# A change to a kernel

A Trainium2 kernel in raw Bass. Each change is traced through the code before it is run; then its result is given, and at the end why.

## The inputs

From the reference program:

~~~python
D_MODEL = 2048
BATCH = 1
SEQ = 512
DEPTH = 1
DEC_BATCH = 8
DEC_SEQ = 8
PAST_LEN = 4096
PAGE_SIZE = 128
D_PLE = 256
NORM_EPS = 1e-6
M_WIDTH = D_MODEL // 2
M_HEADS = 4
M_DH = M_WIDTH // M_HEADS
M_CONV = 4
M_CHUNK = 64
A_WIDTH = D_MODEL - M_WIDTH
A_HEADS = 16
A_DH = A_WIDTH // A_HEADS
A_KV = 4
A_GROUP = A_HEADS // A_KV
CMP_STRIDE = 16
CMP_LEN = 2 * CMP_STRIDE
CMP_HID = 64
SLC_BLK = 64
SLC_TOPN = 16
WINDOW = 512
Q_BLOCK = 128
KV_WIDTH = 6 * A_KV * A_DH
IN_SIZES = (M_WIDTH, M_WIDTH, M_WIDTH, M_HEADS, M_HEADS, A_WIDTH, KV_WIDTH, 3 * A_HEADS, A_WIDTH)
D_IN = sum(IN_SIZES)
SPLIT_AT = tuple(int(v) for v in np.cumsum(IN_SIZES)[:-1])
kernel_name = "hymba_mlstm_nsa_decoder_step"
~~~

The reference program's inputs, by name, type and shape:

~~~text
x_prompt: float32 [1, 512, 2048]
x_sample: float32 [8, 8, 2048]
cache_nsa_kv: float32 [1, 320, 128, 4, 4, 64]
cache_win_kv: float32 [1, 8, 512, 2, 4, 64]
state_mlstm_C: float32 [1, 8, 4, 256, 256]
state_mlstm_n: float32 [1, 8, 4, 256]
state_mlstm_m: float32 [1, 8, 4]
state_mlstm_conv: float32 [1, 8, 3, 1024]
page_table: int32 [8, 32]
p_prompt: float32 [1, 1, 512, 256]
p_sample: float32 [1, 8, 8, 256]
norm_w: float32 [1, 2048]
w_in: float32 [1, 2048, 6712]
m_conv_w: float32 [1, 4, 1024]
m_conv_b: float32 [1, 1024]
m_wq: float32 [1, 4, 256, 256]
m_wk: float32 [1, 4, 256, 256]
m_wv: float32 [1, 4, 256, 256]
m_b_i: float32 [1, 4]
m_b_f: float32 [1, 4]
m_norm_w: float32 [1, 4, 256]
a_q_norm: float32 [1, 64]
a_k_norm: float32 [1, 3, 64]
cmp_pe: float32 [1, 2, 32, 64]
cmp_w1: float32 [1, 2, 32, 64, 64]
cmp_w2: float32 [1, 2, 64, 64]
w_out: float32 [1, 2048, 2048]
ple_proj: float32 [1, 256, 2048]
ple_norm: float32 [1, 2048]
ple_gate: float32 [1, 2048, 2048]
~~~

## The kernel

This version passes the check below. Parts that the changes do not touch are left out, as marked.

~~~python
from contextlib import ExitStack
import numpy as np
import concourse.bass as bass
from concourse import mybir
F32 = mybir.dt.float32
F32R = mybir.dt.float32r
I32 = mybir.dt.int32
ALU = mybir.AluOpType
ACT = mybir.ActivationFunctionType
AX = mybir.AxisListType.X
P = 128
D = 2048
KD = D // P
TP = 512
NB = 8
TS = 8
TSA = NB * TS
T = TP + TSA
TILES = [(t, min(P, T - t)) for t in range(0, T, P)]
D_PLE = 256
PAST = 4096
PAGE = 128
NPG = PAST // PAGE
# ... lines 24 to 26 left out
AH, AD, KV = 16, 64, 4
GRP = AH // KV
AW = 1024
SEG, CLEN = 16, 32
BLK, TOPN = 64, 16
WIN = 512
CH = 512
# ... lines 34 to 38 left out
NCMP_S = PAST // SEG - 1
NBLK = PAST // BLK + 1
C_U, C_O, C_Z, C_IF, C_Q = 0, MW, 2 * MW, 3 * MW, 3 * MW + 2 * MH
C_KV = C_Q + AW
# ... lines 43 to 48 stand in the diff
    def __call__(self, ins):
# ... lines 50 to 52 left out
class Semaphores:
# ... lines 54 to 57 left out
    def __call__(self, name):
        handle = self.stack.enter_context(self.nc.semaphore(name))
# ... lines 60 to 78 left out
    return sum(1 for kind, _ in ITEMS[:j + 1] if kind in kinds)
def project_in(nc, B, a, o):
# ... lines 81 to 83 left out
    with Semaphores(nc) as sem, ExitStack() as ctx:
        sb = lambda n, s, d=F32: ctx.enter_context(nc.sbuf_tensor(n, s, d, side="right"))
        ps = lambda n, s: ctx.enter_context(nc.psum_tensor(n, s, F32))
# ... lines 87 to 91 left out
        rows = sb("p_rows", [P, 5, P])
# ... lines 93 to 95 left out
        row_gtf, part = sb("c_row_gtf", [P, 1]), sb("c_part", [32, 1])
# ... lines 97 to 100 left out
        mm = ps("mm", [P, 3, 2, CH])
# ... lines 102 to 107 left out
        xhi_done, xlo_done, squared, added, ssq_done, rs_ready = (sem(n) for n in (
            "xhi_done", "xlo_done", "squared", "added", "ssq_done", "rs_ready"))
        whi_done, wlo_done, half_done, evac = sem("whi_done"), sem("wlo_done"), sem("half_done"), sem("evac")
        cmp_split, sq_ready, sig_ready, gated = sem("cmp_split"), sem("sq_ready"), sem("sig_ready"), sem("gated")
# ... lines 112 to 115 left out
        block = ctx.enter_context(nc.Block())
# ... lines 117 to 470 left out
        def _(pool):
            step = Chain(pool, pool_step)
            g = nc.gpsimd
            step(g.memset(B.ident[:], 0.0))
            step(g.affine_select(out=B.ident[:], in_=B.ident[:], compare_op=ALU.not_equal, fill=1.0, base=0,
                                 pattern=[[-1, P]], channel_multiplier=1))
            g.iota(row[:], pattern=[[0, 1]], base=0, channel_multiplier=1)
            g.iota(col32, pattern=[[1, 32]], base=0, channel_multiplier=0, allow_small_or_imprecise_dtypes=True)
            g.iota(col128, pattern=[[1, P]], base=0, channel_multiplier=0)
            g.iota(part[:], pattern=[[0, 1]], base=0, channel_multiplier=1,
                   allow_small_or_imprecise_dtypes=True).then_inc(iotas, 1)
            step(g.memset(B.causal[:], 0.0))
            step(g.affine_select(out=B.causal[:], in_=B.causal[:], compare_op=ALU.is_ge, fill=NEG, base=0,
                                 pattern=[[-1, P]], channel_multiplier=1))
            step(g.memset(B.cmpmask[:], 0.0))
            g.affine_select(out=B.cmpmask[:], in_=B.cmpmask[:], compare_op=ALU.is_ge, fill=NEG, base=-(CLEN - 1),
                            pattern=[[P, 4], [-SEG, 32]], channel_multiplier=1).then_inc(ident_ready, 1)
            g.memset(B.upad[:, :, 0:CONV - 1], 0.0)
            pool.wait_ge(small_in, 16 * SMALL)
            g.tensor_copy(B.upad[:, :, PADW:].rearrange("p f (b x) -> p f b x", x=SPAD)[:, :, :, 0:CONV - 1], hist[:]).then_inc(padded, 1)
# ... lines 491 to 503 left out
def mlstm_heads(nc, B, a, o):
# ... lines 505 to 508 left out
    with Semaphores(nc) as sem, ExitStack() as ctx:
        sb = lambda n, s, d=F32, side=None: ctx.enter_context(nc.sbuf_tensor(n, s, d, side=side))
        ps = lambda n, s: ctx.enter_context(nc.psum_tensor(n, s, F32))
# ... lines 512 to 541 left out
        sg_in, stored = sem("m_sg_in"), sem("m_stored")
# ... lines 543 to 551 left out
        block = ctx.enter_context(nc.Block())
# ... lines 553 to 866 left out
        def _(dve):
# ... lines 868 to 943 left out
            v.tensor_scalar(B.grow[0:64, :], B.grow[0:64, :], B.bif[0:64, 0:1], None, ALU.add).then_inc(biased, 1)
# ... lines 945 to 970 left out
            for h in range(MH):
# ... lines 972 to 976 left out
                memories(h)
# ... lines 978 to 983 stand in the diff
        sb = lambda n, s, d=F32: ctx.enter_context(nc.sbuf_tensor(n, s, d))
        ps = lambda n, s: ctx.enter_context(nc.psum_tensor(n, s, F32))
        cpe = sb("cp_pe", [P, 2, 2, 8])
        first, second = sb("cp_first", [P, 4 * 32]), sb("cp_second", [P, 4 * 32])
        hid, gate = sb("cp_hid", [P, 4 * NC]), sb("cp_gate", [P, 4 * NC])
        hidg = sb("cp_hidg", [P, KV, NC])
# ... lines 990 to 995 stand in the diff
        bias_ready, dve_step, act_step = sem("cp_bias_ready"), sem("cp_dve"), sem("cp_act")
        block = ctx.enter_context(nc.Block())
        @block.sync
# ... lines 999 to 1004 stand in the diff
            pe.wait_ge(loaded, 32)
            for c in range(2):
                for i in range(16):
                    x, k = i // 8, i % 8
                    last = nc.tensor.matmul(pbias[64 * c:64 * c + 64, :], B.cw1[:, c, k, 64 * x:64 * x + 64], cpe[:, c, x, k:k + 1],
                                            start=i == 0, stop=i == 15)
            last.then_inc(biased, 1)
            for c in range(2):
                for k in range(8):
# ... lines 1014 to 1019 stand in the diff
            for j in range(GRP):
                for g in range(KV):
# ... lines 1022 to 1027 stand in the diff
            last.then_inc(t_done, 1)
        @block.scalar
        def _(act):
            s_ = nc.scalar
            step = Chain(act, act_step)
            act.wait_ge(biased, 1)
            s_.activation(B.hbias[:], pbias[:], ACT.Copy)
            s_.activation(B.hbias_neg[:], pbias[:], ACT.Copy, scale=-1.0).then_inc(bias_ready, 1)
            act.wait_ge(bias_ready, 1)
            for c in range(2):
                act.wait_ge(hid_done, c + 1)
                s_.activation(first[64 * c:64 * c + 64, :], ph[0:64, c, 0:P], ACT.Copy)
# ... lines 1040 to 1050 stand in the diff
            step = Chain(dve, dve_step)
            step(v.memset(B.vblk[:].rearrange("p g a d -> p (g a d)"), 0.0))
            dve.wait_ge(split, 2)
            v.tensor_tensor(hid[:], first[:, 0:4 * NC], second[:, 4:4 * NC + 4], ALU.add).then_inc(summed_up, 1)
            dve.wait_ge(exp_done, 1)
            step(v.tensor_scalar(gate[:], gate[:], 1.0, None, ALU.add))
            step(v.reciprocal(gate[:], gate[:]))
            v.scalar_tensor_tensor(hidg[:].rearrange("p g n -> p n g"), hid[:].rearrange("p (n g) -> p n g", g=KV), B.hbias[:, 0:1],
                                   gate[:].rearrange("p (n g) -> p n g", g=KV), ALU.add, ALU.mult).then_inc(hid_ready, 1)
            dve.wait_ge(kv_done, 1)
            for j in range(GRP):
                v.tensor_copy(B.vblk[32 * j:32 * j + NC, :, j, :], pv[32 * j:32 * j + NC, :].rearrange("p (g d) -> p g d", g=KV))
            kn = kf[0:NC]
            step(v.tensor_copy(kn, pk[0:NC, :].rearrange("p (g d) -> p g d", g=KV)))
            step(v.tensor_tensor(sq[0:NC], kn, kn, ALU.mult))
            v.tensor_reduce(ms[0:NC, :], sq[0:NC], AX, ALU.add).then_inc(ms_ready, 1)
# ... lines 1067 to 1078 stand in the diff
        pc, pcT = sb("a_pc", [P, KV, 4 * GRP, 32]), sb("a_pcT", [P, KV, TP])
# ... lines 1080 to 1088 stand in the diff
            "a_s", "a_max", "a_prob", "a_recip", "a_scaled", "a_t"))
        t_copied, o_done, out_ready = sem("a_copied"), sem("a_o"), sem("a_out")
        dve_step = sem("a_dve")
        block = ctx.enter_context(nc.Block())
# ... lines 1093 to 1117 stand in the diff
            def scores(d):
# ... lines 1119 to 1124 left out
                for g2 in range(2):
                    half = slice(64 * g2, 64 * g2 + 64)
# ... lines 1127 to 1142 left out
            def values(k):
# ... lines 1144 to 1159 stand in the diff
                for qt in range(4):
                    for j in range(GRP):
                        for g2 in range(2):
                            half = slice(64 * g2, 64 * g2 + 64)
                            c0 = (qt * GRP + j) * 32
                            last = mm(pS[:, gp, g2, c0:c0 + NC], B.qT[half, gp * GRP + j, qt * P:(qt + 1) * P],
                                      B.kcT[half, gp, 0:NC], start=True, stop=True)
                last.then_inc(cs_done, 1)
# ... lines 1168 to 1173 stand in the diff
                for qt in range(4):
                    last = tp(pT[:, g % 2, qt * P:(qt + 1) * P],
                              pc[:, g, qt * GRP:(qt + 1) * GRP, :].rearrange("p h n -> p (h n)"), B.ident[:])
                last.then_inc(ct_done, 1)
# ... lines 1178 to 1183 stand in the diff
            values(ND // 4 - 1)
        @block.scalar
        def _(act):
            s_ = nc.scalar
            def copied(d):
                f, y, qt = duos[d]
                k = d // 4
                act.wait_ge(t_done, d + 1)
                if qt == 0 and k >= 2:
                    act.wait_ge(o_done, k - 1)
                s_.activation(probT[:, k % 2, :, 0:qt + 1, qt * P:(qt + 1) * P],
                              pT[:, :, 0:(qt + 1) * P].rearrange("p x (t q) -> p x t q", q=P), ACT.Copy).then_inc(t_copied, 1)
            for g in range(KV):
                act.wait_ge(cm_ready, g + 1)
                s_.activation(pc[:, g, :, 0:NC], pc[:, g, :, 0:NC], ACT.Exp).then_inc(c_exp, 1)
# ... lines 1199 to 1204 stand in the diff
                if d >= 2:
                    act.wait_ge(t_done, d - 1)
                for g2 in range(2):
                    s_.activation(prob[:, d % 2, g2, 0:(qt + 1) * P], pS[:, d % 2, g2, 0:(qt + 1) * P], ACT.Exp, bias=nmx[:, d, g2:g2 + 1],
# ... lines 1209 to 1215 stand in the diff
            step = Chain(dve, dve_step)
            def compressed(g):
                pos = pc[:, g, :, 0:NC]
                dve.wait_ge(cs_done, g // 2 + 1)
                v.tensor_tensor(pc[:, g, :, :].rearrange("p (t h) n -> p t h n", h=GRP)[:, :, :, 0:NC],
                                pS[:, g // 2, g % 2, :].rearrange("p (t h n) -> p t h n", t=4, h=GRP)[:, :, :, 0:NC],
                                B.cmpmask[:, :, 0:NC].unsqueeze(2).to_broadcast([P, 4, GRP, NC]), ALU.add).then_inc(cs_read, 1)
# ... lines 1223 to 1238 left out
            def maximum(d):
                f, y, qt = duos[d]
                dve.wait_ge(s_done, d + 1)
                v.tensor_reduce(nmx[:, d, :], pS[:, d % 2, :, 0:(qt + 1) * P], AX, ALU.max, negate=True).then_inc(max_ready, 1)
            def scale(d):
                f, y, qt = duos[d]
                dve.wait_ge(recip, d + 1)
                for g2 in range(2):
                    g, j = head(f, g2)
                    col = (1 + y) * AH + g * GRP + j
                    p = prob[:, d % 2, g2, 0:(qt + 1) * P]
# ... lines 1250 to 1259 stand in the diff
            for g in range(KV):
                compressed_prob(g)
            maximum(0)
            for d in range(ND):
                invert(d)
                if d + 1 < ND:
                    maximum(d + 1)
# ... lines 1267 to 1283 stand in the diff
        probT = sb("s_probT", [P, 2, 4, P])
        pgp, imp, top = sb("s_pgp", [32, 264]), sb("s_imp", [32, 72]), sb("s_top", [32, 2, 8])
        bias = sb("s_bias", [P, NBLK])
# ... lines 1287 to 1289 left out
        az = sb("s_az", [P, 8, TSA])
        pw, pc = SC[:, 0:WIN + TSA], SC[:, 1024:1024 + NC]
        pcT = SC[:, 1280:1536].rearrange("p (n r) -> p n r", r=P)
        pwT = SC[:, 2048:2048 + 5 * P].rearrange("p (n r) -> p n r", r=P)
        csq = SC[:, 3072:3584]
# ... lines 1295 to 1305 stand in the diff
            "s_ws", "s_wm", "s_wprob", "s_wt", "s_wtr", "s_wo"))
        cs_done, cm_ready, c_exp, c_prob, ct_done, ct_ready, co_done = (sem(n) for n in (
            "s_cs", "s_cm", "s_cexp", "s_cprob", "s_ct", "s_ctr", "s_co"))
# ... lines 1309 to 1316 stand in the diff
        def load_kv(eng, b, q):
# ... lines 1318 to 1380 stand in the diff
                for nt in range(2):
# ... lines 1382 to 1384 left out
                last.then_inc(kv_done, 1)
            def keys_turned(b):
                pe.wait_ge(kcn_ready, b + 1)
# ... lines 1388 to 1391 left out
                last.then_inc(kt_done, 1)
            def window_scores(b):
                pe.wait_ge(wnd_in, 16 * (b + 1))
# ... lines 1395 to 1402 left out
            def compressed_scores(b):
                pe.wait_ge(kcT_ready, b + 1)
# ... lines 1405 to 1407 left out
            def compressed_turned(b):
                pe.wait_ge(c_prob, b + 1)
                pe.wait_ge(kc_copied, 2 * b + 2)
# ... lines 1411 to 1464 left out
            def values(b, q):
# ... lines 1466 to 1468 left out
                for i in range(4 if q < NQ else 1):
                    for g in range(KV):
                        rows, own = slice(32 * g, 32 * g + 32), half(g % 2)
# ... lines 1472 to 1485 left out
            pe.wait_ge(mine_ready, 1)
# ... lines 1487 to 1522 stand in the diff
                    if j >= 1:
                        values(b, j - 1)
            gather(NB - 1)
        @block.scalar
# ... lines 1527 to 1552 stand in the diff
            for b in range(NB):
# ... lines 1554 to 1556 left out
                s_.activation(pw[:, WIN:WIN + TSA], pO[:, 1, 256:256 + TSA], ACT.Exp, bias=mx[:, 13:14],
                              accum_out=rs[:, 14:15]).then_inc(w_prob, 1)
# ... lines 1559 to 1565 stand in the diff
                        n = min(P, NC - nt * P)
                        src = pT[0:n, nt, :].rearrange("p (g x) -> p g x", g=KV)[:, :, what * AD:(what + 1) * AD]
                        last = s_.activation(dst[0:n, nt, :].rearrange("p (g d) -> p g d", g=KV), src, ACT.Copy)
                    last.then_inc(kc_copied, 1)
# ... lines 1570 to 1576 stand in the diff
                act.wait_ge(cm_ready, b + 1)
                s_.activation(pc, pS[:, 0, 0:NC], ACT.Exp, bias=mx[:, 12:13], accum_out=rs[:, 12:13]).then_inc(c_exp, 1)
                act.wait_ge(ct_done, b + 1)
                for nt in range(2):
                    n = min(P, NC - nt * P)
                    last = s_.activation(pcT[0:n, nt, :], pT[0:n, 0, nt * P:(nt + 1) * P], ACT.Copy)
                last.then_inc(ct_ready, 1)
# ... lines 1584 to 1594 stand in the diff
                if c < NB:
                    act.wait_ge(pv_done, PARTS * b + 4)
                    load_kv(act, c, 1)
            act.wait_ge(B.win_kept, 16 * NB)
        @block.vector
# ... lines 1600 to 1616 stand in the diff
                dve.wait_ge(xa_done, b + 1)
                x = az[:, :, b * TS:(b + 1) * TS]
                v.tensor_tensor(x, x, pO[:, 0, 256:320].rearrange("p (f t) -> p f t", t=TS), ALU.mult).then_inc(out_ready, 1)
# ... lines 1620 to 1637 left out
            for g in range(KV):
                rows = slice(32 * g, 32 * g + 32)
                v.memset(diag[rows, half(g % 2)], 1.0)
                last = v.tensor_copy(pick[rows, 32 * (g // 2):32 * (g // 2) + 32], B.ident[rows, rows])
# ... lines 1642 to 1648 stand in the diff
            dve.wait_ge(az_in, 16)
            for b in range(NB):
# ... lines 1651 to 1659 left out
                dve.wait_ge(kc_copied, 2 * b + 1)
                step(v.tensor_tensor(csq, kcn[:].rearrange("p n c -> p (n c)"), kcn[:].rearrange("p n c -> p (n c)"), ALU.mult))
                v.tensor_reduce(kcms[:], csq.rearrange("p (x d) -> p x d", d=AD), AX, ALU.add).then_inc(ms_ready, 1)
                dve.wait_ge(rstd_ready, b + 1)
                k3 = kcn[:].rearrange("p n (g d) -> p (n g) d", d=AD)
                v.tensor_tensor(k3, k3, kcms[:].unsqueeze(2).to_broadcast([P, 2 * KV, AD]), ALU.mult).then_inc(kcn_ready, 1)
# ... lines 1666 to 1670 left out
                v.tensor_reduce(mx[:, 12:13], pS[:, 0, 0:NC], AX, ALU.max, negate=True).then_inc(cm_ready, 1)
# ... lines 1672 to 1675 left out
                v.tensor_copy(pgp[:, 1:1 + NC], pT[0:32, 1, 0:NC]).then_inc(pg_read, 1)
# ... lines 1677 to 1691 left out
                v.tensor_scalar(bias[:], pT[:, 1, 0:NBLK], NEG, None, ALU.mult).then_inc(bias_read, 1)
# ... lines 1693 to 1704 left out
                for j in range(PARTS):
# ... lines 1706 to 1708 left out
                    if j < NQ:
                        last = v.tensor_copy(probT[:, j % 2], pT[:, j % 2, :].rearrange("p (n r) -> p n r", r=P))
# ... lines 1711 to 1718 stand in the diff
                step(v.reciprocal(col[:, 1:2], col[:, 1:2]))
                step(v.tensor_tensor(col[:, 1:2], col[:, 1:2], gcol[:, 1, b:b + 1], ALU.mult))
                dve.wait_ge(pv_done, PARTS * (b + 1))
                for g in range(KV):
                    rows, own = slice(32 * g, 32 * g + 32), half(g % 2)
# ... lines 1724 to 1727 left out
        def _(pool):
            step = Chain(pool, pool_step)
            g = nc.gpsimd
            step(g.memset(mine[:], 1.0))
            step(g.affine_select(out=mine[:], in_=mine[:], compare_op=ALU.is_ge, fill=0.0, base=0, pattern=[[-TS, NB]], channel_multiplier=1))
            g.affine_select(out=mine[:], in_=mine[:], compare_op=ALU.is_ge, fill=0.0, base=TS - 1, pattern=[[TS, NB]],
                            channel_multiplier=-1).then_inc(mine_ready, 1)
def load_pages(eng, ptab, pages, dst, part, first, begin, end, sem):
    numbers = [eng.value_load(ptab[0:1, first + i:first + i + 1], min_val=0, max_val=pages.shape[0] - 1) for i in range(begin, end)]
    for i, page in zip(range(begin, end), numbers):
        eng.dma_start(dst[:, i, :], pages[bass.ds(page, 1), :, part * CH:(part + 1) * CH].rearrange("x p c -> p (x c)")).then_inc(sem, 16)
def project_out(nc, B, a, o):
    HALF, WCH = T // 2, 2 * P
    NC = D // WCH
    halves = [slice(0, HALF), slice(HALF, T)]
    with Semaphores(nc) as sem, ExitStack() as ctx:
        sb = lambda n, s, d=F32: ctx.enter_context(nc.sbuf_tensor(n, s, d))
        ps = lambda n, s: ctx.enter_context(nc.psum_tensor(n, s, F32))
# ... lines 1746 to 1750 left out
        sq, total, rstd, gate = sb("o_sq", [P, T]), sb("o_sumsq", [P, T]), sb("o_rstd", [P, T]), sb("o_gate", [P, 2, T])
        mm, pp, tr = ps("o_mm", [P, 2, 2, CH]), ps("o_pp", [P, 2, CH]), ps("o_tr", [P, 2, CH])
# ... lines 1753 to 1755 left out
        whi_done, wlo_done, mm_done, added = sem("o_whi_done"), sem("o_wlo_done"), sem("o_mm_done"), sem("o_added")
        squared, summed, ssq_done, rstd_ready = sem("o_squared"), sem("o_summed"), sem("o_ssq_done"), sem("o_rstd_ready")
        hhi_done, hlo_done = sem("o_hhi_done"), sem("o_hlo_done")
        scaled, gate_ready, y_ready, stored = sem("o_scaled"), sem("o_gate_ready"), sem("o_y_ready"), sem("o_stored")
        act_step, dve_step = sem("o_act"), sem("o_dve")
        block = ctx.enter_context(nc.Block())
# ... lines 1762 to 1901 left out
        def _(pool):
            for j in range(KD):
                pool.wait_ge(squared, j + 1)
                if j == 0:
                    nc.gpsimd.tensor_copy(total[:], sq[:]).then_inc(summed, 1)
                else:
                    pool.wait_ge(summed, j)
                    nc.gpsimd.tensor_tensor(total[:], total[:], sq[:], ALU.add).then_inc(summed, 1)
def slot_outs(units, slot, outdma, u, nstg):
    return sum(1 for v in outdma if v <= u and slot[v] % nstg == slot[u] % nstg)
def step_kernel(nc, a, o):
    ctx = ExitStack()
    with ctx:
        B = Buffers()
        sb = lambda n, s, d=F32: ctx.enter_context(nc.sbuf_tensor(n, s, d))
        B.ident = sb("ident", [P, P])
        B.ones = sb("ones", [P, P])
        B.eps = sb("eps", [P, 1])
        B.plenw = sb("plenw", [P, KD])
        mixers = ctx.enter_context(ExitStack())
        mix = lambda n, s, d=F32: mixers.enter_context(nc.sbuf_tensor(n, s, d))
        B.fold = mix("fold", [P, 32])
        B.unfold = mix("unfold", [32, P])
        B.winmask = mix("winmask", [P, TS])
        B.row_tf = mix("row_tf", [P, 1])
        B.col8 = mix("col8", [P, TS])
        B.normw = mix("normw", [P, KD])
        B.convw = mix("convw", [P, 8, CONV])
        B.convb = mix("convb", [P, 8])
        B.qnw = mix("qnw", [P, 1])
        B.knwc = mix("knwc", [P, 3])
        B.knw = mix("knw", [P, 3 * AD])
        B.cw2 = mix("cw2", [P, AD])
        B.bif = mix("bif", [P, 1])
        B.m0 = mix("m0_row", [MH, NB])
        B.ptab = mix("ptab", [1, NB * NPG], I32)
        B.hbias, B.hbias_neg = mix("hbias", [P, 1]), mix("hbias_neg", [P, 1])
        B.qblk = mix("qblk", [P, 2, NB, 64])
        B.ksel_new = mix("ksel_new", [P, 2, TSA])
        B.kwin_new = mix("kwin_new", [P, 2, TSA])
# ... lines 1942 to 1948 stand in the diff
        B.az_dram = nc.dram_tensor("az_scratch", (8, P, T), F32, kind="Internal").ap()
        with ExitStack() as prompt:
            hold = lambda c, n, s, d=F32: c.enter_context(nc.sbuf_tensor(n, s, d))
# ... lines 1952 to 1961 left out
            with ExitStack() as mixer:
                B.upad = hold(mixer, "upad", [P, 8, PADW + NB * SPAD])
                B.grow = hold(mixer, "grow", [P, T])
                project_in(nc, B, a, o)
# ... lines 1966 to 1975 stand in the diff
        mixers.close()
        project_out(nc, B, a, o)
def lay_out(i):
# ... lines 1979 to 1986 left out
    vt = kv[:, :, 3].reshape(npool, 128, 256)
# ... lines 1988 to 2048 left out
    prompt, sample = out["state_prompt"].transpose(0, 2, 1, 3), out["state_sample"].transpose(2, 0, 3, 1, 4)
# ... lines 2050 to 2054 left out
~~~

## The check

Each version is built for the chip and then run in the instruction-level simulator with its race detector on. The run must end, and the outputs must be finite and agree with the reference within bounds. A version can fail by a data race, a semaphore race, a deadlock, NaN or inf, wrong values, a read of memory that it has not written, or a refusal by the build. The simulator fills memory that was never written with NaN and refuses most reads of bytes that still belong to an earlier tile.

## Change 1, to the kernel above

~~~diff
--- before.py
+++ after.py
@@ -43,6 +43,10 @@
 C_G = C_KV + 6 * KV * AD
 C_AZ = C_G + 3 * AH
 NGATE = 2 * MH + 3 * AH
+UP = 8
+UC = UP * PAGE // SEG * KV
+NU = NB * NPG // UP
+UNITS_EARLY = 18
 class Chain:
     def __init__(self, eng, sem, base=0):
         self.eng, self.sem, self.base, self.n = eng, sem, base, 0
@@ -978,6 +982,41 @@
                 if h + 1 < MH:
                     arguments(h + 1)
                     weighted_keys(h + 1)
+def load_unit(sp, B, a, u):
+    if u >= 2:
+        sp.wait_ge(B.h_done, 2 * (u - 1))
+    numbers = [sp.value_load(B.ptab[0:1, u * UP + i:u * UP + i + 1], min_val=0, max_val=a["pages"].shape[0] - 1) for i in range(UP)]
+    for i, page in enumerate(numbers):
+        sp.dma_start(B.comp[:, (u % 2) * UP + i, :], a["pages"][bass.ds(page, 1), :, 0:CH].rearrange("x p c -> p (x c)")).then_inc(
+            B.comp_in[u % 2], 16)
+def hidden_step(nc, pe, B, pH, step):
+    half_unit, k = divmod(step, 8)
+    u, x = divmod(half_unit, 2)
+    if k == 0:
+        if x == 0:
+            pe.wait_ge(B.comp_in[u % 2], 16 * UP * (u // 2 + 1))
+        if half_unit >= len(pH):
+            pe.wait_ge(B.h_split, half_unit + 1 - len(pH))
+    slot = (u % 2) * UP
+    last = nc.tensor.matmul(pH[half_unit % len(pH)][:], B.cw1[:, x, k, :], B.comp[:, slot:slot + UP, k * 64 + x * 32:k * 64 + x * 32 + 32],
+                            start=k == 0, stop=k == 7)
+    if k == 7:
+        last.then_inc(B.h_done, 1)
+def hidden_split(nc, act, B, pH, half_unit):
+    u, x = divmod(half_unit, 2)
+    c, q = divmod(u, NPG // UP)
+    rows = slice(64 * x, 64 * x + 64)
+    act.wait_ge(B.h_done, half_unit + 1)
+    if u >= 2:
+        act.wait_ge(B.h_sum, u - 1)
+    nc.scalar.activation(B.hid[rows, c, q * UC:(q + 1) * UC], pH[half_unit % len(pH)][0:64, :], ACT.Copy)
+    nc.scalar.activation(B.htmp[rows, u % 2, :], pH[half_unit % len(pH)][64:128, :], ACT.Copy).then_inc(B.h_split, 1)
+def hidden_added(nc, dve, B, u):
+    c, q = divmod(u, NPG // UP)
+    lost = 0 if q else KV
+    dve.wait_ge(B.h_split, 2 * u + 2)
+    x = B.hid[:, c, q * UC - KV + lost:(q + 1) * UC - KV]
+    nc.vector.tensor_tensor(x, x, B.htmp[:, u % 2, lost:UC], ALU.add).then_inc(B.h_sum, 1)
 def compress_prompt(nc, B, a):
     NC = NCMP_P
     with Semaphores(nc) as sem, ExitStack() as ctx:
@@ -990,6 +1029,7 @@
         sq, ms = sb("cp_sq", [32, KV, AD]), sb("cp_ms", [32, KV])
         kf = sb("cp_kf", [32, KV, AD])
         pbias, ph, pk, pv, pt = ps("cp_pbias", [P, 1]), ps("cp_ph", [P, 2, CH]), ps("cp_pk", [32, KV * AD]), ps("cp_pv", [P, KV * AD]), ps("cp_pt", [P, 2, 32])
+        pH = [ps(f"cp_pH{i}", [P, UC]) for i in range(2)]
         loaded, biased, hid_done, split, summed_up, exp_done, hid_ready = (sem(n) for n in (
             "cp_loaded", "cp_biased", "cp_hid_done", "cp_split", "cp_summed", "cp_exp", "cp_hid_ready"))
         kv_done, ms_ready, rstd_ready, k_ready, t_done = (sem(n) for n in ("cp_kv", "cp_ms_ready", "cp_rstd", "cp_kready", "cp_t"))
@@ -999,6 +1039,8 @@
         def _(sp):
             sp.dma_start(B.cw1[:], a["cmp_w1"]).then_inc(loaded, 16)
             sp.dma_start(cpe[:], a["cmp_pe"]).then_inc(loaded, 16)
+            load_unit(sp, B, a, 0)
+            load_unit(sp, B, a, 1)
             sp.wait_ge(loaded, 32)
         @block.tensor
         def _(pe):
@@ -1014,6 +1056,8 @@
                     last = nc.tensor.matmul(ph[:, c, 0:P], B.cw1[:, c, k, :], B.cmpin[:, :, k * 64 + c * 32:k * 64 + c * 32 + 32],
                                             start=k == 0, stop=k == 7)
                 last.then_inc(hid_done, 1)
+            for k in range(8):
+                hidden_step(nc, pe, B, pH, k)
             pe.wait_ge(hid_ready, 1)
             for g in range(KV):
                 nc.tensor.matmul(pk[0:NC, g * AD:(g + 1) * AD], hidg[0:64, g, :], B.cw2[0:64, :], start=True, stop=True)
@@ -1022,6 +1066,8 @@
                     last = nc.tensor.matmul(pv[32 * j:32 * j + NC, g * AD:(g + 1) * AD], hidg[64:128, g, :], B.cw2[64:128, :],
                                             start=True, stop=True)
             last.then_inc(kv_done, 1)
+            for k in range(8, 16):
+                hidden_step(nc, pe, B, pH, k)
             pe.wait_ge(k_ready, 1)
             for gp in range(2):
                 last = nc.tensor.transpose(pt[:, gp, 0:NC], kf[0:NC, 2 * gp:2 * gp + 2, :].rearrange("p x d -> p (x d)"), B.ident[0:NC, 0:NC])
@@ -1040,11 +1086,13 @@
                 s_.activation(second[64 * c:64 * c + 64, :], ph[64:128, c, 0:P], ACT.Copy).then_inc(split, 1)
             act.wait_ge(summed_up, 1)
             s_.activation(gate[:], hid[:], ACT.Exp, bias=B.hbias_neg[:, 0:1], scale=-1.0).then_inc(exp_done, 1)
+            hidden_split(nc, act, B, pH, 0)
             act.wait_ge(ms_ready, 1)
             step(s_.activation(ms[0:NC, :], ms[0:NC, :], ACT.Ln, bias=B.eps[0:NC, 0:1], scale=1.0 / AD))
             s_.activation(ms[0:NC, :], ms[0:NC, :], ACT.Exp, scale=-0.5).then_inc(rstd_ready, 1)
             act.wait_ge(t_done, 1)
             s_.activation(B.kcT[:, :, 0:NC], pt[:, :, 0:NC], ACT.Copy)
+            hidden_split(nc, act, B, pH, 1)
         @block.vector
         def _(dve):
             v = nc.vector
@@ -1067,12 +1115,15 @@
             dve.wait_ge(rstd_ready, 1)
             step(v.tensor_tensor(kn, kn, ms[0:NC, :].unsqueeze(2).to_broadcast([NC, KV, AD]), ALU.mult))
             v.tensor_tensor(kn, kn, B.knw[0:NC, 0:AD].unsqueeze(1).to_broadcast([NC, KV, AD]), ALU.mult).then_inc(k_ready, 1)
+            hidden_added(nc, dve, B, 0)
 def attend_prompt(nc, B, a, o):
     assert TP // BLK <= TOPN and TP <= WIN
     NC = NCMP_P
     NF = AH // 2
     duos = [(f, y, qt) for f in range(NF) for y in range(2) for qt in range(4)]
     ND = len(duos)
+    NAZ = 3
+    STEPS = 4
     with Semaphores(nc) as sem, ExitStack() as ctx:
         sb = lambda n, s, d=F32: ctx.enter_context(nc.sbuf_tensor(n, s, d))
         ps = lambda n, s: ctx.enter_context(nc.psum_tensor(n, s, F32))
@@ -1080,9 +1131,10 @@
         cmx, csum = sb("a_cmax", [P, KV, 4 * GRP]), sb("a_csum", [P, KV, 4 * GRP])
         prob, probT = sb("a_p", [P, 2, 2, TP]), sb("a_pT", [P, 2, 2, 4, TP])
         nmx, rs = sb("a_nmax", [P, ND, 2]), sb("a_rowsum", [P, ND, 2])
-        az, cat = sb("a_siluz", [P, 4, TP]), sb("a_cat", [P, 2, TP])
-        pS, pT, pO = ps("a_pS", [P, 2, 2, CH]), ps("a_pT2", [P, 2, CH]), ps("a_pO", [P, 2, CH])
-        az_in, stored = [sem(f"a_az_in{i}") for i in range(4)], [sem("a_stored0"), sem("a_stored1")]
+        az, cat = sb("a_siluz", [P, NAZ, TP]), sb("a_cat", [P, 2, TP])
+        pS, pT, pO = ps("a_pS", [P, 2, 2, CH]), ps("a_pT2", [P, 2, CH]), ps("a_pO", [P, CH])
+        pH = [ps("a_pH", [P, UC])]
+        az_in, stored = [sem(f"a_az_in{i}") for i in range(NAZ)], [sem("a_stored0"), sem("a_stored1")]
         cs_done, cs_read, cm_ready, c_exp, c_prob, ct_done, ct_ready = (sem(n) for n in (
             "a_cs", "a_cs_read", "a_cm", "a_cexp", "a_cprob", "a_ct", "a_ct_ready"))
         s_done, max_ready, p_ready, recip, scaled, t_done = (sem(n) for n in (
@@ -1093,25 +1145,23 @@
         head = lambda f, g2: (2 * (f // GRP) + g2, f % GRP)
         @block.sync
         def _(sp):
+            for u in range(2, UNITS_EARLY + 2):
+                load_unit(sp, B, a, u)
+        @block.gpsimd
+        def _(pool):
             def gate(f):
-                if f >= 4:
-                    sp.wait_ge(out_ready, f - 3)
-                sp.dma_start(az[:, f % 4, :], B.az_dram[f, :, 0:TP]).then_inc(az_in[f % 4], 16)
-            for f in range(4):
+                if f >= NAZ:
+                    pool.wait_ge(out_ready, f - NAZ + 1)
+                pool.dma_start(az[:, f % NAZ, :], B.az_dram[f, :, 0:TP]).then_inc(az_in[f % NAZ], 16)
+            for f in range(NAZ):
                 gate(f)
             for f in range(NF):
-                first = f * (NPG // NF)
-                numbers = [sp.value_load(B.ptab[0:1, first + i:first + i + 1], min_val=0, max_val=a["pages"].shape[0] - 1)
-                           for i in range(NPG // NF)]
-                for i, page in enumerate(numbers):
-                    sp.dma_start(B.comp[:, first + i, :],
-                                 a["pages"][bass.ds(page, 1), :, 0:CH].rearrange("x p c -> p (x c)")).then_inc(B.comp0_in, 16)
-                sp.wait_ge(out_ready, f + 1)
-                sp.dma_start(B.cat_dram[8 + f, :, 0:TP], cat[:, f % 2, :]).then_inc(stored[f % 2], 16)
-                if f + 4 < NF:
-                    gate(f + 4)
+                pool.wait_ge(out_ready, f + 1)
+                pool.dma_start(B.cat_dram[8 + f, :, 0:TP], cat[:, f % 2, :]).then_inc(stored[f % 2], 16)
+                if f + NAZ < NF:
+                    gate(f + NAZ)
             for i in range(2):
-                sp.wait_ge(stored[i], 16 * NF // 2)
+                pool.wait_ge(stored[i], 16 * NF // 2)
         @block.tensor
         def _(pe):
             mm, tp = nc.tensor.matmul, nc.tensor.transpose
@@ -1144,16 +1194,16 @@
                 f, y = k // 2, k % 2
                 vt = (B.vsel, B.vwin)[y]
                 if y == 0:
-                    if f >= 2:
-                        pe.wait_ge(out_ready, f - 1)
+                    if f >= 1:
+                        pe.wait_ge(out_ready, f)
                     for g2 in range(2):
                         g, j = head(f, g2)
-                        mm(pO[64 * g2:64 * g2 + 64, f % 2, :], B.vblk[:, g, j, :], pcT[:, g, :], start=True, stop=False)
+                        mm(pO[64 * g2:64 * g2 + 64, :], B.vblk[:, g, j, :], pcT[:, g, :], start=True, stop=False)
                 pe.wait_ge(t_copied, 4 * k + 4)
                 for i in range(4):
                     for g2 in range(2):
                         g, j = head(f, g2)
-                        last = mm(pO[64 * g2:64 * g2 + 64, f % 2, i * P:TP], vt[:, i, g * AD:(g + 1) * AD],
+                        last = mm(pO[64 * g2:64 * g2 + 64, i * P:TP], vt[:, i, g * AD:(g + 1) * AD],
                                   probT[:, k % 2, g2, i, i * P:TP], start=False, stop=y == 1 and i == 3)
                 last.then_inc(o_done, 1)
             for gp in range(2):
@@ -1168,6 +1218,8 @@
             scores(0)
             scores(1)
             for g in range(KV):
+                for k in range(4):
+                    hidden_step(nc, pe, B, pH, 16 + 4 * g + k)
                 pe.wait_ge(c_prob, g + 1)
                 if g >= 2:
                     pe.wait_ge(ct_ready, g - 1)
@@ -1178,6 +1230,8 @@
             for d in range(ND):
                 if d + 2 < ND:
                     scores(d + 2)
+                for k in range(STEPS):
+                    hidden_step(nc, pe, B, pH, 32 + STEPS * d + k)
                 turned(d)
                 if d % 4 == 0 and d:
                     values(d // 4 - 1)
@@ -1199,6 +1253,8 @@
             for g in range(KV):
                 act.wait_ge(ct_done, g + 1)
                 s_.activation(pcT[:, g, :], pT[:, g % 2, :], ACT.Copy).then_inc(ct_ready, 1)
+                if g % 2:
+                    hidden_split(nc, act, B, pH, 2 + g // 2)
             for d in range(ND):
                 f, y, qt = duos[d]
                 act.wait_ge(max_ready, d + 1)
@@ -1209,7 +1265,10 @@
                                   accum_out=rs[:, d, g2:g2 + 1]).then_inc(p_ready, 1)
                 if d >= 1:
                     copied(d - 1)
+                if d >= 2 and d % 2 == 0:
+                    hidden_split(nc, act, B, pH, 4 + d // 2 - 1)
             copied(ND - 1)
+            hidden_split(nc, act, B, pH, 4 + ND // 2 - 1)
         @block.vector
         def _(dve):
             v = nc.vector
@@ -1250,10 +1309,10 @@
                     v.tensor_scalar(p, p, rs[:, d, g2:g2 + 1], B.gsig[:, qt, col:col + 1], ALU.mult, ALU.mult).then_inc(scaled, 1)
             def output(f):
                 dve.wait_ge(o_done, 2 * f + 2)
-                dve.wait_ge(az_in[f % 4], 16 * (f // 4 + 1))
+                dve.wait_ge(az_in[f % NAZ], 16 * (f // NAZ + 1))
                 if f >= 2:
                     dve.wait_ge(stored[f % 2], 16 * (f // 2))
-                v.tensor_tensor(cat[:, f % 2, :], pO[:, f % 2, :], az[:, f % 4, :], ALU.mult).then_inc(out_ready, 1)
+                v.tensor_tensor(cat[:, f % 2, :], pO[:], az[:, f % NAZ, :], ALU.mult).then_inc(out_ready, 1)
             step(v.memset(pc[:].rearrange("p g h n -> p (g h n)"), 0.0))
             for g in range(KV):
                 compressed(g)
@@ -1267,17 +1326,20 @@
                 scale(d)
                 if d % 8 == 2 and d >= 8:
                     output(d // 8 - 1)
+                if d % 4 == 1:
+                    hidden_added(nc, dve, B, 1 + d // 4)
             output(NF - 1)
+            hidden_added(nc, dve, B, 1 + ND // 4)
 def attend_samples(nc, B, a, o):
-    NC, NQ, QP, HP = NCMP_S, PAST // CH, NPG // 4, NPG // 2
+    NC, NQ, QP = NCMP_S, PAST // CH, NPG // 4
     NH, PARTS = KV * NC, NQ + 1
     with Semaphores(nc) as sem, ExitStack() as ctx:
         sb = lambda n, s, d=F32: ctx.enter_context(nc.sbuf_tensor(n, s, d))
         ps = lambda n, s: ctx.enter_context(nc.psum_tensor(n, s, F32))
-        comp, kvp = B.comp, sb("s_kv", [P, NPG, CH])
-        wnd, cw1, cw2 = sb("s_wnd", [P, 2 * 2 * WIN]), sb("cw1_sample", [P, 2, 8, P]), sb("s_cw2", [P, P])
+        kvp = sb("s_kv", [P, NPG, CH])
+        wnd, cw2 = sb("s_wnd", [P, 2 * 2 * WIN]), sb("s_cw2", [P, P])
         SC = sb("s_scores", [P, PAST + TSA])
-        first, second = sb("s_first", [P, KV * PAST // SEG]), sb("s_second", [P, KV * PAST // SEG])
+        sig = sb("s_sigmoid", [P, KV * PAST // SEG])
         hidg = sb("s_hidg", [P, KV, NC + 1])
         kcn, kcms = sb("s_kcn", [P, 2, KV * AD]), sb("s_kcms", [P, 2 * KV])
         kcT, vc = sb("s_kcT", [P, 2, 256]), sb("s_vc", [P, 2, KV * AD])
@@ -1295,11 +1357,12 @@
         turn_t, spreadg = SC[0:TSA, 0:TS], SC[0:TSA, TS:TS + 3 * P].rearrange("p (y c) -> p y c", y=3)
         chunk = lambda j: SC[:, j * CH:(j + 1) * CH] if j < NQ else SC[:, PAST:PAST + TSA]
         newmask = lambda b: B.newmask[:, b * TSA:(b + 1) * TSA]
-        gate = second[:, 0:NH]
+        gate = sig[:, 0:NH]
         half = lambda gp: slice(64 * gp, 64 * gp + 64)
-        pS, pT, pO, pH = (ps(n, [P, 2, CH]) for n in ("s_pS", "s_pT", "s_pO", "s_pH"))
-        kv_in, comp_in = [sem(f"s_kv_in{i}") for i in range(4)], [sem(f"s_comp_in{i}") for i in range(2)]
-        cw1_in, az_in, wnd_in, stored = sem("s_cw1_in"), sem("s_az_in"), sem("s_wnd_in"), sem("s_stored")
+        pS, pT, pO = (ps(n, [P, 2, CH]) for n in ("s_pS", "s_pT", "s_pO"))
+        pH = [ps(f"s_pH{i}", [P, UC]) for i in range(2)]
+        kv_in = [sem(f"s_kv_in{i}") for i in range(4)]
+        az_in, wnd_in, stored = sem("s_az_in"), sem("s_wnd_in"), sem("s_stored")
         gate_parts, mine_ready, gates_done, gates_read, consts = (sem(n) for n in (
             "s_gate_parts", "s_mine_ready", "s_gates_done", "s_gates_read", "s_consts"))
         ws_done, wm_ready, w_prob, wt_done, wt_ready, wo_done = (sem(n) for n in (
@@ -1309,8 +1372,8 @@
         pg_read, sel_mask, bias_done, bias_read = sem("s_pg"), sem("s_selmask"), sem("s_bias_done"), sem("s_bias_read")
         ss_done, sc_evac, mx_ready, p_ready, t_done, t_copied, pv_done = (sem(n) for n in (
             "s_ss", "s_sce", "s_mxr", "s_p", "s_t", "s_tc", "s_pv"))
-        h_done, h_split, hid_sum, sig_ready, hid_ready, kv_done, kc_copied, ms_ready, rstd_ready, kcn_ready, kt_done, kcT_ready = (
-            sem(n) for n in ("s_h", "s_hsplit", "s_hsum", "s_sig", "s_hid", "s_kvd", "s_kcc", "s_ms", "s_rstd", "s_kcnr", "s_kt", "s_kcTr"))
+        sig_ready, hid_ready, kv_done, kc_copied, ms_ready, rstd_ready, kcn_ready, kt_done, kcT_ready = (
+            sem(n) for n in ("s_sig", "s_hid", "s_kvd", "s_kcc", "s_ms", "s_rstd", "s_kcnr", "s_kt", "s_kcTr"))
         x_ready, xa_done, out_ready = sem("s_x"), sem("s_xa"), sem("s_outr")
         act_step, dve_step, pool_step = sem("s_act_step"), sem("s_dve_step"), sem("s_pool_step")
         block = ctx.enter_context(nc.Block())
@@ -1318,63 +1381,36 @@
             load_pages(eng, B.ptab, a["pages"], kvp, 1, b * NPG, q * QP, (q + 1) * QP, kv_in[q])
         @block.sync
         def _(sp):
-            kept = {}
-            def numbers(c, i):
-                return sp.value_load(B.ptab[0:1, c * NPG + i:c * NPG + i + 1], min_val=0, max_val=a["pages"].shape[0] - 1)
-            def compression(c, part):
-                for i in range(part * HP, (part + 1) * HP):
-                    page = numbers(c, i)
-                    if i // QP in (0, 2):
-                        kept[c, i] = page
-                    sp.dma_start(comp[:, i, :], a["pages"][bass.ds(page, 1), :, 0:CH].rearrange("x p c -> p (x c)")).then_inc(comp_in[part], 16)
-            def keys_values(b, q):
-                for i in range(q * QP, (q + 1) * QP):
-                    page = kept.pop((b, i)) if b else numbers(b, i)
-                    sp.dma_start(kvp[:, i, :], a["pages"][bass.ds(page, 1), :, CH:2 * CH].rearrange("x p c -> p (x c)")).then_inc(kv_in[q], 16)
-            sp.dma_start(cw1[:], a["cmp_w1"]).then_inc(cw1_in, 16)
             sp.dma_start(wnd[:], a["win_pages"][0]).then_inc(wnd_in, 16)
-            keys_values(0, 0)
+            load_kv(sp, 0, 0)
             sp.dma_start(az[:], B.az_dram[:, :, TP:T].rearrange("f p t -> p f t")).then_inc(az_in, 16)
-            sp.wait_ge(h_done, 2)
-            compression(1, 0)
-            keys_values(0, 2)
-            sp.wait_ge(h_done, 4)
-            compression(1, 1)
+            load_kv(sp, 0, 2)
             for b in range(NB):
-                if b + 2 < NB:
-                    sp.wait_ge(h_done, 4 * (b + 1) + 2)
-                    compression(b + 2, 0)
+                u = UNITS_EARLY + 2 + 2 * b
+                if u < NU:
+                    load_unit(sp, B, a, u)
                 if b + 1 < NB:
                     sp.wait_ge(wo_done, b + 1)
                     sp.dma_start(wnd[:], a["win_pages"][b + 1]).then_inc(wnd_in, 16)
-                if b + 2 < NB:
-                    sp.wait_ge(h_done, 4 * (b + 1) + 4)
-                    compression(b + 2, 1)
+                if u + 1 < NU:
+                    load_unit(sp, B, a, u + 1)
                 if b + 1 < NB:
                     sp.wait_ge(pv_done, PARTS * b + 2)
-                    keys_values(b + 1, 0)
+                    load_kv(sp, b + 1, 0)
                     sp.wait_ge(pv_done, PARTS * b + 6)
-                    keys_values(b + 1, 2)
+                    load_kv(sp, b + 1, 2)
             sp.wait_ge(out_ready, NB)
             sp.dma_start(B.cat_dram[8:16, :, TP:T].rearrange("f p t -> p f t"), az[:]).then_inc(stored, 16)
             sp.wait_ge(stored, 16)
         @block.tensor
         def _(pe):
             mm, tp = nc.tensor.matmul, nc.tensor.transpose
-            def hidden(c, i, steps):
-                if c >= NB:
+            def hidden(b, i, steps):
+                half_unit = 2 * UNITS_EARLY + 4 * b + i
+                if half_unit >= 2 * NU:
                     return
-                cc, x = i // 2, i % 2
                 for k in steps:
-                    if k == 0:
-                        if c and x == 0:
-                            pe.wait_ge(comp_in[cc], 16 * HP * c)
-                        if 4 * c + i >= 2:
-                            pe.wait_ge(h_split, 4 * c + i - 1)
-                    last = mm(pH[:, x, :], cw1[:, x, k, :], comp[:, HP * cc:HP * cc + HP, k * 64 + x * 32:k * 64 + x * 32 + 32],
-                              start=k == 0, stop=k == 7)
-                    if k == 7:
-                        last.then_inc(h_done, 1)
+                    hidden_step(nc, pe, B, pH, 8 * half_unit + k)
             def second_layer(b):
                 pe.wait_ge(hid_ready, b + 1)
                 pe.wait_ge(t_copied, PARTS * b)
@@ -1487,36 +1523,31 @@
             for y in range(3):
                 last = mm(pO[:, 0, y * NB:(y + 1) * NB], spreadg[:, y, :], mine[:], start=True, stop=True)
             last.then_inc(gates_done, 1)
-            pe.wait_ge(cw1_in, 16)
-            pe.wait_ge(B.comp0_in, 16 * NPG)
-            for i in range(4):
-                hidden(0, i, range(8))
             pe.wait_ge(consts, 1)
             for b in range(NB):
-                c = b + 1
                 window_scores(b)
-                hidden(c, 0, range(8))
+                hidden(b, 0, range(8))
                 if b:
                     gather(b - 1)
                 second_layer(b)
-                hidden(c, 1, range(8))
+                hidden(b, 1, range(8))
                 keys_turned(b)
-                hidden(c, 2, range(0, 2))
+                hidden(b, 2, range(0, 2))
                 compressed_scores(b)
-                hidden(c, 2, range(2, 5))
+                hidden(b, 2, range(2, 5))
                 compressed_turned(b)
-                hidden(c, 2, range(5, 7))
+                hidden(b, 2, range(5, 7))
                 compressed_values(b)
                 window_turned(b)
-                hidden(c, 2, range(7, 8))
-                hidden(c, 3, range(0, 2))
+                hidden(b, 2, range(7, 8))
+                hidden(b, 3, range(0, 2))
                 window_values(b)
                 block_bias(b)
                 for j in range(PARTS):
                     scores(b, j)
                     if j in (2, 4, 6):
-                        hidden(c, 3, range(1 + j // 2, 2 + j // 2))
-                hidden(c, 3, range(5, 8))
+                        hidden(b, 3, range(1 + j // 2, 2 + j // 2))
+                hidden(b, 3, range(5, 8))
                 for j in range(PARTS + 1):
                     if j < PARTS:
                         turned(b, j)
@@ -1527,26 +1558,21 @@
         def _(act):
             s_ = nc.scalar
             step = Chain(act, act_step)
-            def split(c, i):
-                if c >= NB:
-                    return
-                cc, x = i // 2, i % 2
-                act.wait_ge(h_done, 4 * c + i + 1)
-                s_.activation(first[half(x), cc * CH:(cc + 1) * CH], pH[0:64, x, :], ACT.Copy)
-                s_.activation(second[half(x), cc * CH:(cc + 1) * CH], pH[64:128, x, :], ACT.Copy).then_inc(h_split, 1)
+            def split(b, i):
+                half_unit = 2 * UNITS_EARLY + 4 * b + i
+                if half_unit < 2 * NU:
+                    hidden_split(nc, act, B, pH, half_unit)
             def sigmoid(c, part):
                 if c >= NB:
                     return
                 if part == 0:
-                    act.wait_ge(hid_sum, c + 1)
-                    step(s_.activation(gate, first[:, 0:NH], ACT.Exp, scale=-1.0))
+                    act.wait_ge(B.h_sum, NPG // UP * (c + 1))
+                    step(s_.activation(gate, B.hid[:, c, 0:NH], ACT.Exp, bias=B.hbias_neg[:, 0:1], scale=-1.0))
                 elif part == 1:
                     step(s_.activation(gate, gate, ACT.Ln, bias=1.0))
                 else:
                     s_.activation(gate, gate, ACT.Exp, scale=-1.0).then_inc(sig_ready, 1)
             load_kv(act, 0, 1)
-            for i in range(4):
-                split(0, i)
             for part in range(3):
                 sigmoid(0, part)
             load_kv(act, 0, 3)
@@ -1559,7 +1585,7 @@
                 if b:
                     act.wait_ge(pv_done, PARTS * b)
                     load_kv(act, b, 3)
-                split(c, 0)
+                split(b, 0)
                 act.wait_ge(kv_done, b + 1)
                 for what, dst in ((0, kcn), (1, vc)):
                     for nt in range(2):
@@ -1570,7 +1596,7 @@
                 act.wait_ge(ms_ready, b + 1)
                 step(s_.activation(kcms[:], kcms[:], ACT.Ln, bias=B.eps[:, 0:1], scale=1.0 / AD))
                 s_.activation(kcms[:], kcms[:], ACT.Exp, scale=-0.5).then_inc(rstd_ready, 1)
-                split(c, 1)
+                split(b, 1)
                 act.wait_ge(kt_done, b + 1)
                 s_.activation(kcT[:, :, 0:NC], pS[:, 0, :].rearrange("p (g n) -> p g n", g=2)[:, :, 0:NC], ACT.Copy,
                               scale=B.knwc[:, 2:3]).then_inc(kcT_ready, 1)
@@ -1584,11 +1610,11 @@
                 act.wait_ge(wt_done, b + 1)
                 s_.activation(pwT[:, 0:4, :], pT[:, 0, :].rearrange("p (n r) -> p n r", r=P), ACT.Copy)
                 s_.activation(pwT[0:TSA, 4, :], pT[0:TSA, 1, 256:256 + P], ACT.Copy).then_inc(wt_ready, 1)
-                split(c, 2)
+                split(b, 2)
                 act.wait_ge(mx_ready, b + 1)
                 for j in range(PARTS):
                     if j == 2:
-                        split(c, 3)
+                        split(b, 3)
                     if j in (4, 5, 6):
                         sigmoid(c, j - 4)
                     s_.activation(chunk(j), chunk(j), ACT.Exp, bias=mx[:, 11:12], accum_out=rs[:, j:j + 1]).then_inc(p_ready, 1)
@@ -1600,17 +1626,16 @@
         def _(dve):
             v = nc.vector
             step = Chain(dve, dve_step)
-            def hidden_sum(c):
-                if c >= NB:
-                    return
-                dve.wait_ge(h_split, 4 * c + 4)
-                v.scalar_tensor_tensor(first[:, 0:NH], first[:, 0:NH], B.hbias[:, 0:1], second[:, KV:NH + KV], ALU.add, ALU.add).then_inc(hid_sum, 1)
+            def added(b, i):
+                u = UNITS_EARLY + 2 * b + i
+                if u < NU:
+                    hidden_added(nc, dve, B, u)
             def hidden_gated(c):
                 if c >= NB:
                     return
                 dve.wait_ge(sig_ready, c + 1)
-                v.tensor_tensor(hidg[:, :, 0:NC].rearrange("p g n -> p n g"), first[:, 0:NH].rearrange("p (n g) -> p n g", g=KV),
-                                gate.rearrange("p (n g) -> p n g", g=KV), ALU.mult).then_inc(hid_ready, 1)
+                v.scalar_tensor_tensor(hidg[:, :, 0:NC].rearrange("p g n -> p n g"), B.hid[:, c, 0:NH].rearrange("p (n g) -> p n g", g=KV),
+                                       B.hbias[:, 0:1], gate.rearrange("p (n g) -> p n g", g=KV), ALU.add, ALU.mult).then_inc(hid_ready, 1)
             def scaled(y, bank, by):
                 v.scalar_tensor_tensor(out[:, y, :], pO[:, bank, 0:P], by, diag[:], ALU.mult, ALU.mult).then_inc(x_ready, 1)
             def gathered(b):
@@ -1642,7 +1667,6 @@
             last.then_inc(consts, 1)
             dve.wait_ge(gates_done, 1)
             v.tensor_copy(gcol[:].rearrange("p y b -> p (y b)"), pO[:, 0, 0:3 * NB]).then_inc(gates_read, 1)
-            hidden_sum(0)
             hidden_gated(0)
             dve.wait_ge(consts, 1)
             dve.wait_ge(gates_read, 1)
@@ -1711,8 +1735,8 @@
                     else:
                         last = v.tensor_copy(probT[0:TSA, j % 2, 0, :], pT[0:TSA, j % 2, 0:P])
                     last.then_inc(t_copied, 1)
-                    if j == 2:
-                        hidden_sum(c)
+                    if j in (0, 2):
+                        added(b, j // 2)
                     if j == 6:
                         hidden_gated(c)
                 step(v.tensor_reduce(col[:, 1:2], rs[:, 0:PARTS], AX, ALU.add))
@@ -1942,7 +1966,9 @@
         B.vsel_new = mix("vsel_new", [TSA, KV * AD])
         B.vwin_new = mix("vwin_new", [TSA, KV * AD])
         B.gsig = mix("gsig", [P, 5, 3 * AH])
-        B.comp0_in, B.win_kept = (ctx.enter_context(nc.semaphore(n)) for n in ("comp0_in", "win_kept"))
+        B.win_kept = ctx.enter_context(nc.semaphore("win_kept"))
+        B.comp_in = [ctx.enter_context(nc.semaphore(f"comp_in{i}")) for i in range(2)]
+        B.h_done, B.h_split, B.h_sum = (ctx.enter_context(nc.semaphore(n)) for n in ("h_done", "h_split", "h_sum"))
         B.cat_dram = nc.dram_tensor("cat_scratch", (KD, P, T), F32, kind="Internal").ap()
         B.gates_dram = nc.dram_tensor("gates_scratch", (2, T, MW), F32, kind="Internal").ap()
         B.ch_dram = nc.dram_tensor("conv_scratch", (8, P, T), F32, kind="Internal").ap()
@@ -1966,10 +1992,12 @@
                 mlstm_heads(nc, B, a, o)
             B.wide = mixers.enter_context(nc.sbuf_tensor("wide", [P, NPG * CH], F32, side="right"))
             B.newmask = mixers.enter_context(nc.sbuf_tensor("newmask", [P, NB * (TSA + TS)], F32, side="right"))
-            B.cw1 = hold(prompt, "cw1_prompt", [P, 2, 8, P])
+            B.cw1 = mixers.enter_context(nc.sbuf_tensor("cw1", [P, 2, 8, P], F32, side="right"))
+            B.htmp = mixers.enter_context(nc.sbuf_tensor("hid_second", [P, 2, UC], F32, side="right"))
             B.kcT = hold(prompt, "kcT", [P, 2, 32])
             B.vblk = hold(prompt, "vblk", [P, KV, GRP, AD])
-            B.comp = B.wide[:].rearrange("p (n c) -> p n c", c=CH)
+            B.comp = B.wide[:, 0:2 * UP * CH].rearrange("p (n c) -> p n c", c=CH)
+            B.hid = B.wide[:, 2 * UP * CH:2 * UP * CH + NB * KV * PAST // SEG].rearrange("p (b c) -> p b c", b=NB)
             compress_prompt(nc, B, a)
             attend_prompt(nc, B, a, o)
         attend_samples(nc, B, a, o)
~~~

### Trace

1. The diff, hunk by hunk.
- Constants: UP=8, UC=8·128/16·4=256, NU=8·32/8=32, UNITS_EARLY=18.
- Helpers: `load_unit`, `hidden_step`, `hidden_split`, `hidden_added`, over `B.comp`, `B.hid`, `B.htmp`, PSUM `pH` and semaphores `comp_in`, `h_done`, `h_split`, `h_sum`.
- `compress_prompt`: two `cp_pH` tensors; loads units 0 and 1; computes unit 0.
- `attend_prompt`: `az` 4 to 3 slots, `pO` 2 banks to 1, one `a_pH`, sync loads units 2 to 19, az/cat DMAs move to gpsimd, hidden work inserted on PE, ACT, DVE.
- `attend_samples`: own `cw1`, `first`, `second`, `comp_in`, `h_*` removed; `sig` added; hidden work becomes units 18 to 31; the bias moves into `sigmoid` and `hidden_gated`.
- `step_kernel`: four kinds of semaphore; `cw1` and `htmp` on the right side; `wide` cut into `comp` and `hid`.

2. Coverage. Half units run 0 to 63. Compress runs steps 0..15, halves 0 and 1. Attend runs `16 + 4 * g + k`, halves 2 and 3, then `32 + STEPS * d + k` with ND=64, steps 32..287, halves 4 to 35. Samples run 36+4b+i, ending at b=6, i=3, half 63; b=7 gives 64 and returns. Loads: 0, 1; 2..19; `UNITS_EARLY + 2 + 2 * b` gives 20..31. Nothing is missing or doubled.

3. Does a load overwrite a slot still being read? `sp.wait_ge(B.h_done, 2 * (u - 1))`: u=2 waits 2, so unit 0 is consumed; u=19 waits 36, units 0 to 17. Reading waits `16 * UP * (u // 2 + 1)`: 128 for unit 0, 1280 for unit 18. The next use of a slot's semaphore starts only after PE has passed the full count, so no mixed increments can meet the wait.

4. Space. `comp` takes 2·8·512=8192 floats of `wide` and `hid` takes 8·1024=8192, together exactly NPG·CH=16384. In attend, `htmp` adds 2 KiB and `az` gives 2 KiB back, while `cw1` only changes side. In samples `cw1` leaves (8 KiB, replaced on the right), one 4 KiB buffer goes and `htmp` adds 2 KiB. Growth is nil or negative there.

5. PSUM. Do two [P,256] tensors share one bank, letting PE write `pH[1]` while ACT reads `pH[0]`? The passing compress layout bears on it: simply packed, `pbias` 4 B, `ph` 4096 B and `pk` 1024 B would put `pv` at 5124..6148, so its g=3 matmul would cross 6144; the Trainium skill allows a matmul output one bank only. So simple packing is excluded and bank-sized allocation fits. By banks: compress 1+2+1+1+1+2=8; attend 4+2+1+1=8; samples 2+2+2+2=8. All fit. A finer allocator that put the two halves together is not visible here; that residue stays.

6. Attend with one `pH`. PE at k=0 waits `h_split >= half_unit`. Half 3 at g=2 waits 3: ACT's g=1 turn waits `ct_done` 2, which precedes on PE, and then splits half 2. In the main loop PE at even d from 2 on waits for ACT's turn d split (half 3+d/2). That turn needs `maximum(d)`, made in DVE turn d-1 from `scores(d)` issued at PE d-2, and `copied(d-1)`, which needs `turned(d-1)` at PE d-1. For d=2 and d=62 alike, no link points forward. For odd d=4k+1, `copied(4k)` needs `o_done` k-1, from `values(k-2)` at PE d=4k-4, earlier. The last split, half 35, follows `copied(ND - 1)` and needs only PE turns 62 and 63.

7. `htmp` reuse: `act.wait_ge(B.h_sum, u - 1)` requires unit u-2 added. Half 6 (u=3, ACT d=6) needs 2: `hidden_added` of unit 1 at DVE d=1. Half 8 (u=4, d=10) needs 3: unit 2 at DVE d=5, which waits `h_split` 6, split 5 at ACT d=4. Half 34 needs 16, reached at DVE d=57. No cycle.

8. Single `pO`. `values(2f)` at PE d=8f+4 waits `out_ready` f. `output(f-1)` runs at DVE d=8f+2 and needs `o_done` 2f, from PE d=8f. At f=7: `output(6)` at d=58, PE at d=60. The gpsimd queue stores f after `out_ready` f+1, then loads slot f%3 for f+3; DVE waits `16 * (f // NAZ + 1)` and `stored`. Each `stored` ends at 64, equal to 16·8//2.

9. `hidden_added` columns. For q=0: hid[0:252] += htmp[4:256]; for q=3: hid[764:1020] += htmp[0:256]. This is first(n)+second(n+1), as the removed `second[:, KV:NH + KV]` had it. ACT meanwhile writes later columns only; q=1 touches 252..255 after `h_split >= 2u+2`. Readers take `0:NH`=1020, all written.

10. Samples, PE and ACT. PE half 36+4b+i waits all halves up to two back. hidden(b,2) needs split(b,0), placed ahead of ACT's `kv_done` wait; hidden(b,3) needs split(b,1), ahead of ACT's `kt_done` wait. split(b,3) at j=2 needs PE's `range(5, 8)`, issued before `turned`. `added(b,1)` needs split(b,3), which precedes ACT's Exp of chunk 2. For b=0, split waits `h_sum` 17 and 18 have been made. Unit 20 loads at `h_done` 38, before PE hidden(1,0).

11. Removed `hid_sum`: it also ordered ACT's rewrite of `gate` after DVE's previous read. The new `h_sum >= 4(c+1)` is 8 for c=1, already met in the prompt. Is the WAR open? `hidden_gated(b)` increments `hid_ready`; PE's `second_layer` waits `hid_ready` b+1; ACT waits `kv_done` b+1 before reaching `sigmoid(b+1, 0)`. That chain orders it. For c=7 the wait is 32, reached when unit 31 is added at b=6, j=2, before ACT's j=4 needs it.

12. Values: `scale=-1.0, bias=hbias_neg` gives exp(-(x+b)); the gate product uses `B.hbias` with ALU.add then mult. This equals the old sum-then-gate. `hbias_neg` is written in compress, in an earlier block. `cw1` is read only after `pe.wait_ge(loaded, 32)`.

13. Compress order: ACT split 0 needs PE's first eight steps, issued before `hid_ready`'s wait; split 1 comes after `t_done`; DVE's add comes last. No loop.

14. Weighing: no fault follows from the printed lines. The riskiest change is the lost `hid_sum` ordering on `gate`, closed by `act.wait_ge(kv_done, b + 1)`; the remaining doubt is the bank placement of the half-bank `pH` pair. The forecast is that the version should pass.

Verdict before the run: it passes the check (chance of passing: 85 in 100).

### Result

The version passed the check. It also gave the right result on a Trainium2 chip.

## Why change 1 passed

A near version failed with a data race:

~~~text
PsumBankConflict: PSUM bank conflict (core 0): PE WRITE(cp_pH) and the earlier Activation READ(cp_pH) both use PSUM bank 6, partitions 0-31, and nothing orders them: the earlier instruction is Activation instruction #491 and engine PE is only synchronized with Activation instructions through #490.
Prior Instruction I-9788 : ACT Activation wait:S[h_done]>=1 out=[dt.float32@wide_set+8192:[[16384, 64], [1, 256]]] in=[dt.float32@cp_pH_set:[[512, 64], [1, 256]], 0, 1, 0] func=ActivationFunctionType.Copy 
[cut]
~~~

From that version to this one (the hunks that bear on the fault; one other is left out):

~~~diff
--- before.py
+++ after.py
@@ -996,8 +996,8 @@
         if x == 0:
             pe.wait_ge(B.comp_in[u % 2], 16 * UP * (u // 2 + 1))
-        if half_unit >= 2:
-            pe.wait_ge(B.h_split, half_unit - 1)
+        if half_unit >= len(pH):
+            pe.wait_ge(B.h_split, half_unit + 1 - len(pH))
     slot = (u % 2) * UP
-    last = nc.tensor.matmul(pH[:, x, 0:UC], B.cw1[:, x, k, :], B.comp[:, slot:slot + UP, k * 64 + x * 32:k * 64 + x * 32 + 32],
+    last = nc.tensor.matmul(pH[half_unit % len(pH)][:], B.cw1[:, x, k, :], B.comp[:, slot:slot + UP, k * 64 + x * 32:k * 64 + x * 32 + 32],
                             start=k == 0, stop=k == 7)
     if k == 7:
@@ -1010,6 +1010,6 @@
     if u >= 2:
         act.wait_ge(B.h_sum, u - 1)
-    nc.scalar.activation(B.hid[rows, c, q * UC:(q + 1) * UC], pH[0:64, x, 0:UC], ACT.Copy)
-    nc.scalar.activation(B.htmp[rows, u % 2, :], pH[64:128, x, 0:UC], ACT.Copy).then_inc(B.h_split, 1)
+    nc.scalar.activation(B.hid[rows, c, q * UC:(q + 1) * UC], pH[half_unit % len(pH)][0:64, :], ACT.Copy)
+    nc.scalar.activation(B.htmp[rows, u % 2, :], pH[half_unit % len(pH)][64:128, :], ACT.Copy).then_inc(B.h_split, 1)
 def hidden_added(nc, dve, B, u):
     c, q = divmod(u, NPG // UP)
@@ -1030,5 +1030,5 @@
         kf = sb("cp_kf", [32, KV, AD])
         pbias, ph, pk, pv, pt = ps("cp_pbias", [P, 1]), ps("cp_ph", [P, 2, CH]), ps("cp_pk", [32, KV * AD]), ps("cp_pv", [P, KV * AD]), ps("cp_pt", [P, 2, 32])
-        pH = ps("cp_pH", [P, 2, UC])
+        pH = [ps(f"cp_pH{i}", [P, UC]) for i in range(2)]
         loaded, biased, hid_done, split, summed_up, exp_done, hid_ready = (sem(n) for n in (
             "cp_loaded", "cp_biased", "cp_hid_done", "cp_split", "cp_summed", "cp_exp", "cp_hid_ready"))
@@ -1134,5 +1134,5 @@
         az, cat = sb("a_siluz", [P, NAZ, TP]), sb("a_cat", [P, 2, TP])
         pS, pT, pO = ps("a_pS", [P, 2, 2, CH]), ps("a_pT2", [P, 2, CH]), ps("a_pO", [P, CH])
-        pH = ps("a_pH", [P, 2, UC])
+        pH = [ps("a_pH", [P, UC])]
         az_in, stored = [sem(f"a_az_in{i}") for i in range(NAZ)], [sem("a_stored0"), sem("a_stored1")]
         cs_done, cs_read, cm_ready, c_exp, c_prob, ct_done, ct_ready = (sem(n) for n in (
~~~

The easiest place to break is compress. ACT's split of half 0 waits only for `h_done` 1, and PE goes on to half 1 with no wait on that split: with two buffers, `pe.wait_ge(B.h_split, half_unit + 1 - len(pH))` starts at half 2. So half 1 may be written while half 0 is read. That is safe only because `pH = [ps(f"cp_pH{i}", [P, UC]) for i in range(2)]` makes two PSUM tensors, which evidently get separate banks.

The near version kept both halves in `ps("cp_pH", [P, 2, UC])`: 2·256·4 = 2048 bytes, one bank. Its message names ACT I-9788, reading `cp_pH` into `wide` at 8192, which is half 0. The PE write carries no id, but it must be half 1, since half 0's write precedes that read through `h_done`. Disjoint columns did not help.

The rule is in the message and in the Trainium skill's PSUM page, which agree: two engines may not use one bank × 32-partition quadrant together.

Attend has room for only one bank, so `pH = [ps("a_pH", [P, UC])]` makes the same wait demand every earlier split. The printed message does not show how the near version's two halves in one bank of `a_pH` would have fared in attend.

The trace in hindsight. Step 5 decided it: it asked whether PE could write `pH[1]` while ACT reads `pH[0]`, and excluded simple packing because `pv` at 5124..6148 would cross 6144. Step 6 closed the single-buffer case through the `h_split` wait. The doubt left in step 5, that a finer allocator might "put the two halves together", is settled by the pass. The near version's bank 6 also fits step 5's bank count: `pbias` 1, `ph` 2, `pk`, `pv` and `pt` 1 each put `cp_pH` at bank 6. Step 6 leaves the unprinted body of `scores` and `invert` unexamined.

To carry over. When PE fills one half of a PSUM double buffer while another engine empties the other, check that the halves lie in different banks, not merely different columns; where only one bank is left, check that the writer waits for the last read.
